# Transformer trunk: gated mixer, sparse attention, convolutional feed-forward, layer embeddings

A Trainium2 kernel in Tile, and a series of changes to it. Each change is traced through the code, then its result is given.

The trunk keeps eight [128, 512] residual tiles and adds the output of each mixer and feed-forward block to them; large products run as three float32r matmuls over high and low splits. The sparse-attention mixer walks 16 heads by six `UNITS`, 96 steps, tracing `scores` at a step, `probs` four steps later and `values` two steps after that. Side jobs (query stacks, compressed attention, embeddings, output projections) are mostly placed by `then`, which takes the first step where `fits` holds, and they run from `todo` after that step's `values`. Tensor, vector, scalar and GpSimd instructions of this loop are chained per engine by `in_source_order`. Data edges and pool slots (28 for `y`, 6 for `sc`, 4, 3 and 1 PSUM banks) supply the remaining order.

## The inputs

The reference program's inputs, by name, type and shape:

~~~text
x: float32 [1, 512, 1024]
p: float32 [2, 1, 512, 256]
ab_norm_g: float32 [1, 1024]
ab_w_in: float32 [1, 1024, 3080]
ab_conv_w: float32 [1, 4, 512]
ab_conv_b: float32 [1, 512]
ab_ret_norm_g: float32 [1, 512]
ab_ig_b: float32 [1, 4]
ab_fg_b: float32 [1, 4]
ab_m_norm_g: float32 [1, 512]
ab_w_out: float32 [1, 1024, 1024]
nsa_norm_g: float32 [1, 1024]
nsa_w_in: float32 [1, 1024, 1840]
nsa_q_norm_g: float32 [1, 64]
nsa_k_norm_g: float32 [1, 3, 64]
nsa_cmp_pos_k: float32 [1, 32, 64]
nsa_cmp_pos_v: float32 [1, 32, 64]
nsa_cmp_w1k: float32 [1, 2048, 256]
nsa_cmp_w2k: float32 [1, 256, 64]
nsa_cmp_w1v: float32 [1, 2048, 256]
nsa_cmp_w2v: float32 [1, 256, 64]
nsa_gate_b: float32 [1, 48]
nsa_w_out: float32 [1, 1024, 1024]
ffn_norm_g: float32 [2, 1024]
ffn_w_up: float32 [2, 1024, 5632]
ffn_conv_w: float32 [2, 3, 2816]
ffn_conv_b: float32 [2, 2816]
ffn_w_down: float32 [2, 2816, 1024]
ple_w: float32 [2, 256, 1024]
ple_norm_g: float32 [2, 1024]
ple_gate_norm_g: float32 [2, 1024]
ple_w_gate: float32 [2, 1024, 1024]
~~~

## The kernel

This version passes the check below. Parts that the changes do not touch are left out, as marked.

~~~python
from collections import defaultdict
from contextlib import ExitStack, contextmanager
import numpy as np
import concourse.bass as bass
import concourse.tile as tile
from concourse import mybir
from concourse._compat import with_exitstack
from concourse.masks import make_identity
F32 = mybir.dt.float32
F32R = mybir.dt.float32r
BF16 = mybir.dt.bfloat16
I32 = mybir.dt.int32
AF = mybir.ActivationFunctionType
ALU = mybir.AluOpType
AX = mybir.AxisListType.X
PSUM = bass.MemoryType.PSUM
P = 128
T = 512
NTT = T // P
D = 1024
KD = D // P
FF = 2816
NF = FF // P
PARTS = ((0, 8), (8, 16), (16, 22))
EPS = 1e-6
NEG = -1e30
OFF = (0, 512, 1024, 896)
SPAN = 1280
WARM = 10
LAG, VALUES_LAG, OUT_WAIT = 4, 2, 3
LAST_AT = (100, 102)
PACE, SLACK = 1800, {"T": 2500, "V": 1000, "S": 1000, "G": 1500}
EMBED_AT = (0, 1, 2, 6, 12, 17, 22, 27)
OUT_AT = (63, 67, 71, 75, 80, 86, 99, 103)
UNITS = ((3, (0,)), (3, (1,)), (2, (0,)), (2, (1,)), (1, (0, 1)), (0, (0, 1)))
BANKS = {"a": 4, "b": 3, "o": 1}
AHEAD = 500
C_AB, C_NSA, C_FFN, C_PLE, C_PLG = 0, 8, 16, 32, 48
C_FCW = 64
C_FCB = C_FCW + 2 * 3 * NF
C_ACW = C_FCB + 2 * NF
C_ACB = C_ACW + 4 * 4
C_IG = C_ACB + 4
C_FG = C_IG + 1
C_NGB = C_FG + 1
C_POS = C_NGB + 1
C_ABG = C_POS + 64
NCOL = C_ABG + 8
class Norm:
    def __init__(self):
        self.h, self.l = [], []
class Trunk:
    def __init__(self, ctx, tc, ins, out):
        self.tc, self.nc, self.I, self.out = tc, tc.nc, ins, out
        self.uid = 0
        self.turn = 0
        self.cycle = ("a",)
        self.lo_seq = "v"
        nc = self.nc
        self.const = ctx.enter_context(tc.tile_pool(name="const", bufs=1))
        self.wp = ctx.enter_context(tc.tile_pool(name="wp", bufs=3))
        self.yp = ctx.enter_context(tc.tile_pool(name="yp", bufs=28))
        self.scp = ctx.enter_context(tc.tile_pool(name="scp", bufs=6))
        self.tiny = ctx.enter_context(tc.tile_pool(name="tiny", bufs=4))
        self.pp = ctx.enter_context(tc.tile_pool(name="pp", bufs=2, space=PSUM))
        self.ones = self.const.tile([P, P], F32, name="ones")
        nc.gpsimd.memset(self.ones, 1.0)
        self.cols0 = self.const.tile([P, KD], F32, name="cols0")
        self.cols = self.const.tile([P, NCOL], F32, name="cols")
        self.hp = ctx.enter_context(tc.tile_pool(name="hp", bufs=1))
        self.dram = ctx.enter_context(tc.tile_pool(name="dram", bufs=1, space=bass.MemoryType.DRAM))
        self.ep = ctx.enter_context(tc.tile_pool(name="ep", bufs=1))
        self.h = [None] * KD
        self.ident = self.const.tile([P, P], F32, name="ident")
        make_identity(nc, self.ident)
        nc.scalar.activation(self.small(1), self.ones[:, 0:1], AF.Copy)
    def behind(self, *engines):
        traced = self.nc.cur_bb.bb.instructions
        stack = ExitStack()
        for e in engines:
            stack.enter_context(self.tc.issue_after(next(i for i in reversed(traced) if i.engine == e.engine)))
        return stack
    @contextmanager
    def in_source_order(self, *engines):
# ... lines 85 to 90 left out
        for i in traced[begin:]:
            if i.engine in kinds:
                if i.engine in ahead:
                    self.tc.add_manual_dep(i, ahead[i.engine].name, mybir.DependencyInfo(mybir.DependencyClass.NoSync, mybir.DependencyReason.DATA), reason="in_source_order")
                ahead[i.engine] = i
    def pair(self, k, dtype):
        return self.hp.tile([P, 2, T], dtype, name=self.nm("hp"), tag=f"hp{k}")
# ... lines 98 to 104 left out
    def slot(self, k, dtype=F32):
        return self.ep.tile([P, 2, T], dtype, name=self.nm("ep"), tag=f"ep{k}")
    def nm(self, s):
        self.uid += 1
        return f"{s}_{self.uid}"
    def col(self, c, p0=0, p1=P):
        return (self.cols0 if c < KD else self.cols)[p0:p1, c : c + 1]
    def ps(self, tag):
        return self.pp.tile([P, T], F32, name=self.nm("ps"), tag=tag, bufs=BANKS[tag])
    def bank(self):
        self.turn = (self.turn + 1) % len(self.cycle)
        return self.ps(self.cycle[self.turn])
    def sc(self):
        return self.scp.tile([P, T], F32, name=self.nm("sc"), tag="sc")
    def y(self):
        return self.yp.tile([P, T], F32R, name=self.nm("y"), tag="y")
    def small(self, n, p=P):
        return self.tiny.tile([p, n], F32, name=self.nm("tiny"), tag=f"t{n}")
    def split(self, hi, lo, src, eng=None):
        self.nc.scalar.activation(hi, src, AF.Copy)
        (eng or self.nc.vector).tensor_tensor(lo, src, hi.bitcast(F32), ALU.subtract)
    def load_late(self, src):
        raw = self.wp.tile([P, 1024], F32, name=self.nm("wr"), tag="wr")
        hi = self.wp.tile([P, 1024], F32R, name=self.nm("wh"), tag="wh")
        lo = self.wp.tile([P, 1024], F32R, name=self.nm("wl"), tag="wl")
# ... lines 130 to 132 left out
    def load(self, src, n=1024, cuts=1):
        nc = self.nc
        eng = {"v": nc.vector, "g": nc.gpsimd}[self.lo_seq[0]]
        self.lo_seq = self.lo_seq[1:] + self.lo_seq[0]
        raw = self.wp.tile([P, 1024], F32, name=self.nm("wr"), tag="wr")
        hi = self.wp.tile([P, 1024], F32R, name=self.nm("wh"), tag="wh")
        lo = self.wp.tile([P, 1024], F32R, name=self.nm("wl"), tag="wl")
        with self.tc.high_priority(offset=AHEAD):
            for c in range(cuts):
                s = slice(n // cuts * c, n // cuts * (c + 1))
                nc.sync.dma_start(raw[:, s], src[:, s])
                self.split(hi[:, s], lo[:, s], raw[:, s], eng)
        return hi, lo
    def mm3(self, out, ah, al, bh, bl, first, last):
        mm = self.nc.tensor.matmul
        mm(out, ah, bh, start=first, stop=False)
        mm(out, ah, bl, start=False, stop=False)
        mm(out, al, bh, start=False, stop=last)
    def packed(self, src):
        raw = self.wp.tile([P, 1024], F32, name=self.nm("wr"), tag="wr")
        w = self.wp.tile([P, 1024], F32R, name=self.nm("wh"), tag="wh").rearrange("p (k c m) -> p k c m", k=KD, c=2)
# ... lines 154 to 165 left out
    def packed_sum(self, ps):
        s = self.sc()
        self.nc.scalar.activation(s[0:64], ps[64:128], AF.Copy)
        self.nc.vector.tensor_tensor(s[0:64], s[0:64], ps[0:64], ALU.add)
        return s
    def rsqrt(self, x, n, p=P):
        y, root = self.rsqrt_parts(x, n, p)
        for f in root:
            f()
        return y
    def rsqrt_parts(self, x, n, p=P):
        nc = self.nc
        y = self.small(n, p)
        t = self.small(n, p)
        def seed():
            nc.vector.tensor_scalar(t.bitcast(I32), x.bitcast(I32), 1, None, ALU.logical_shift_right)
            nc.vector.tensor_scalar(y.bitcast(I32), t.bitcast(I32), -1, 0x5F3759DF, ALU.mult, ALU.add)
        def newton():
            nc.vector.tensor_tensor(t, y, y, ALU.mult)
            nc.vector.scalar_tensor_tensor(t, t, -0.5, x, ALU.mult, ALU.mult)
            nc.vector.scalar_tensor_tensor(y, t, 1.5, y, ALU.add, ALU.mult)
        return y, [seed] + [newton] * 3
    def acc_square(self, n, k, src):
        nc = self.nc
        if k == 0:
            n.acc = self.scp.tile([P, T], F32, name=self.nm("acc"), tag="acc", bufs=1)
# ... lines 192 to 197 left out
    def norm_step(self, n, c0, k):
        self.norm_parts(n, c0, k)
        self.acc_square(n, k, self.h[k])
# ... lines 201 to 208 left out
    def norm_in(self, c0):
        n = Norm()
        for k in range(KD):
            self.norm_step(n, c0, k)
        return n
    def norm_scale(self, n):
        self.norm_sum(n)
        self.norm_cast(n)
# ... lines 217 to 224 left out
    def spread(self, cols):
        pb = self.ps("b")
        for j in range(NTT):
            self.nc.tensor.transpose(pb[:, j * P : (j + 1) * P], cols[j].to_broadcast([P, P]), self.ident)
        return pb
    def norm_cast(self, n):
        n.b = self.scp.tile([P, T], F32, name=self.nm("rb"), tag="rb", bufs=2)
        self.nc.scalar.activation(n.b, self.spread([n.r[:, j : j + 1] for j in range(NTT)]), AF.Copy)
    def ws(self, src, n, w=None, cols=slice(0, T)):
        hi, lo = w or self.load(src)
        ps = self.bank()[:, cols]
# ... lines 236 to 240 left out
        def __init__(self, trunk, src, n, ts=range(NTT)):
            self.k, self.src, self.n, self.ts = trunk, src, n, ts
            self.ps = [trunk.bank() for _ in ts]
# ... lines 244 to 252 left out
    def tokens(self, src, n):
        t = self.Tokens(self, src, n)
        t.steps(0, 4)
        return t.ps
    def out_piece(self, src, half, m, oh, ol):
        if m % 2 == 0:
            self.wo = self.load(src[half, m // 2])
        self.out_add(m, self.out_products(self.wo, m, oh, ol))
    def out_products(self, w, m, oh, ol):
        hi, lo = w
        ps = self.bank()
        for k in range(4):
            s = slice((m % 2) * 512 + k * P, (m % 2) * 512 + (k + 1) * P)
            self.mm3(ps, hi[:, s], lo[:, s], oh[k], ol[k], k == 0, k == 3)
        return ps
    def out_add(self, m, ps):
        self.nc.vector.tensor_tensor(self.h[m], self.h[m], ps, ALU.add)
    def out_proj(self, src, half, oh, ol):
        for m in range(KD):
            self.out_piece(src, half, m, oh, ol)
    def ab_mixer(self):
        nc, I, tc = self.nc, self.I, self.tc
        with ExitStack() as ctx:
            ap = ctx.enter_context(tc.tile_pool(name="ab", bufs=1))
            warm = ap.tile([P, T], BF16, name="warm")
# ... lines 278 to 281 left out
            madd = ap.tile([P, P], F32, name="madd")
            nc.gpsimd.memset(madd, 0.0)
            nc.gpsimd.affine_select(madd, madd, pattern=[[1, P]], compare_op=ALU.is_ge, fill=-NEG, base=0, channel_multiplier=-1)
            pick = ap.tile([P, 4, 4], F32, name="pick")
            nc.gpsimd.memset(pick, 0.0)
            nc.gpsimd.affine_select(pick, pick, pattern=[[1, 4], [-1, 4]], compare_op=ALU.not_equal, fill=1.0, base=0, channel_multiplier=0)
            sel = ap.tile([P, 4, 4], F32R, name="sel")
            nc.scalar.activation(sel, pick, AF.Copy)
            gmd = self.dram.tile([4, T], F32, name="gmd")
            def conv_start(idx, place, ps):
                nc.vector.tensor_tensor(place, ps, n.b, ALU.mult)
                return place
            def mqk_tile():
                return ap.tile([P, T], F32R, name=self.nm("mqk"), tag="mqk", bufs=8)
# ... lines 296 to 306 left out
            def rot_tile(idx):
                tab = [ap.tile([P, T], F32, name=self.nm("tab"), tag="tab", bufs=3) for _ in range(2)]
# ... lines 309 to 320 left out
            def values(ps):
                vs = []
                for t in range(NTT):
                    v = ap.tile([P, 2, T], F32R, name=self.nm("v"), tag="v", bufs=4)
# ... lines 325 to 346 left out
            def s_tile():
                return ap.tile([P, 2, SPAN], F32R, name=self.nm("s"), tag="s", bufs=2)
# ... lines 349 to 394 left out
            def square(num):
                sq = self.sc()
                nc.scalar.activation(sq, num, AF.Square)
                return sq
            def square_sums(hd, sq, ss):
                pss = self.ps("b")
                for j in range(NTT):
                    nc.tensor.matmul(pss[:, 2 * j : 2 * j + 2], sq[:, j * P : (j + 1) * P], self.ones[:, 0:2], start=True, stop=True)
                nc.vector.tensor_copy(ss[:, hd::4], pss[:, 0:8:2])
# ... lines 404 to 409 left out
            def gated(num, g, gain, place):
                nc.vector.scalar_tensor_tensor(place, num, self.col(gain), g, ALU.mult, ALU.mult)
                return place
# ... lines 413 to 418 left out
            def forget_chain():
                gi, gf, ga = self.sc()[0:4], self.sc()[0:4], ap.tile([4, T], F32, name="ga")
# ... lines 421 to 438 left out
            def key_columns(gi):
                pt = self.ps("b")
                for j in range(NTT):
                    nc.tensor.transpose(pt[:, 4 * j : 4 * j + 4], gi[:, j * P : (j + 1) * P], self.ident[0:4, 0:4])
                nc.vector.tensor_copy(ae, pt[:, 0:16])
            ae = ap.tile([P, 16], F32, name="ae")
# ... lines 445 to 492 left out
            def ret_gate(hd):
                self.cycle = ("b", "o")
                return gate_tile(I["w_rg"][hd], AF.Silu)
            def ret_out(hd, s, g):
                num = attend(hd, s, rv)
                gated(num, g, C_ABG + hd, ru[hd])
                return square(num)
# ... lines 500 to 561 left out
            def first_out(m):
                self.out_piece(I["w_abo"], 0, m, [h for h, _ in ro], [l for _, l in ro])
# ... lines 564 to 581 left out
            def place(m):
                if m % 2 == 0:
                    self.both = self.slot(m // 2)
                return self.both[:, m % 2]
# ... lines 586 to 590 left out
    def nsa_mixer(self):
        nc, I, tc = self.nc, self.I, self.tc
        self.keep = self.dram.tile([D, T], F32, name="keep")
        for m in (0, 1, 4, 5):
            nc.sync.dma_start(self.keep[m * P : (m + 1) * P], self.h[m])
        with ExitStack() as ctx:
            np_ = ctx.enter_context(tc.tile_pool(name="nsa", bufs=1))
            identb = np_.tile([P, P], BF16, name="identb")
            nc.vector.tensor_copy(identb, self.ident)
            maskf = np_.tile([P, P], F32, name="maskf")
            nc.gpsimd.memset(maskf, 0.0)
            nc.gpsimd.affine_select(maskf, maskf, pattern=[[-1, P]], compare_op=ALU.is_ge, fill=NEG, base=0, channel_multiplier=1)
            maskb = np_.tile([P, P], BF16, name="maskb")
            nc.vector.tensor_copy(maskb, maskf)
            maskc = np_.tile([P, NTT, 32], F32, name="maskc")
# ... lines 606 to 608 left out
            valid = np_.tile([P, 1], F32, name="valid")
            nc.gpsimd.affine_select(valid, self.ones[:, 0:1], pattern=[[0, 1]], compare_op=ALU.is_ge, fill=0.0, base=-31, channel_multiplier=1)
            gains = np_.tile([P, 4, 64], F32, name="gains")
# ... lines 612 to 614 left out
            gate = np_.tile([P, NTT, 16, 3], F32, name="gate")
            kc = np_.tile([P, 2, 64], F32R, name="kc")
            vc = [np_.tile([P, 4, P], F32R, name=f"vc{g}") for g in range(2)]
            rows4 = np_.tile([P, 4], F32, name="rows4")
# ... lines 619 to 621 left out
            vv = [np_.tile([P, 2, 2, P], F32R, name=f"vv{t}") for t in range(NTT)]
            def pt_tile(shape):
                return np_.tile(shape, F32R, name=self.nm("pt"), tag="pt1", bufs=4)
# ... lines 625 to 672 left out
            def key_stack(t, kk):
                st = np_.tile([P, 2, 2, 3, 64], F32R, name=self.nm("st"), tag="p", bufs=2)
# ... lines 675 to 685 left out
            def blocks(which, hT):
                xf = np_.tile([P, 16, 64], F32, name=self.nm("xf"), tag="p", bufs=2)
# ... lines 688 to 726 left out
            def second(which, hh, hl):
                po = self.ps("o")
                for g in range(1 + which):
                    out = po[:, 64 * g : 64 * g + 64] if which else po[0:64, 0:64]
                    for q in range(2):
                        ws = slice(P * which + 64 * q, P * which + 64 * q + 64)
# ... lines 733 to 736 left out
            def cmp_keys(po):
                kr = self.sc()
                nc.scalar.activation(kr[0:64, 0:64], po[0:64, 0:64], AF.Copy)
                nc.vector.tensor_tensor(kr[0:64, 64:128], kr[0:64, 0:64], kr[0:64, 0:64], ALU.mult)
                ss = self.small(1)
                nc.vector.tensor_reduce(ss[0:64], kr[0:64, 64:128], AX, ALU.add)
                nc.vector.tensor_scalar(ss[0:64], ss[0:64], 1.0 / 64, EPS, ALU.mult, ALU.add)
                r = self.rsqrt(ss[0:64], 1, 64)
                nc.vector.scalar_tensor_tensor(kr[0:64, 64:128], kr[0:64, 0:64], r, gains[0:64, 1], ALU.mult, ALU.mult)
                st = np_.tile([64, 3, 64], F32R, name="stc")
                nc.scalar.activation(st[:, 1], kr[0:64, 64:128], AF.Copy)
                nc.vector.tensor_tensor(st[:, 2], kr[0:64, 64:128], st[:, 1].bitcast(F32), ALU.subtract)
                nc.vector.tensor_copy(st[:, 0], st[:, 2])
                return st
            def cmp_keys_t(st):
                pk = self.ps("b")
                for a in range(2):
                    src = st[:, 1 - a : 3 - a].bitcast(F32).rearrange("p a d -> p (a d)")
                    nc.tensor.transpose(pk[:, 64 * a : 64 * a + 64], src, self.ident[0:64, 0:64])
                nc.scalar.activation(kc.rearrange("p a n -> p (a n)"), pk[:, 0:P], AF.Copy)
            def cmp_values(po):
                tmp = self.sc()
                for g in range(2):
                    hi, lo = tmp[:, P * g : P * g + 64], tmp[:, P * g + 64 : P * g + P]
                    nc.scalar.activation(hi.bitcast(F32R), po[:, 64 * g : 64 * g + 64], AF.Copy)
                    nc.vector.tensor_tensor(lo, po[:, 64 * g : 64 * g + 64], hi, ALU.subtract)
                    both = tmp[:, P * g : P * g + P].unsqueeze(1).to_broadcast([P, 4, P])
                    nc.vector.tensor_tensor(vc[g], both, rows4.unsqueeze(2).to_broadcast([P, 4, P]), ALU.mult)
            def q_copy(ps, t0):
                both = self.slot(2 + t0 // 2)
                for i in range(2):
                    nc.scalar.activation(both[:, i], ps[i], AF.Copy, scale=n.r[:, t0 + i : t0 + i + 1])
                return both
            def q_sums(zq, ss, t, eng):
                z, sq = zq[t // 2][:, t % 2], []
                def squares():
                    sq.append(self.sc())
                    eng.tensor_tensor(sq[0], z, z, ALU.mult)
                return [squares, lambda: nc.vector.tensor_reduce(ss[:, 8 * t : 8 * t + 8], sq[0].rearrange("p (h d) -> p h d", h=8), AX, ALU.add)]
            def q_factor(ss):
                r, root = self.rsqrt_parts(ss, 32)
                mean = lambda: nc.vector.tensor_scalar(ss, ss, 1.0 / 64, EPS, ALU.mult, ALU.add)
                scale = lambda: nc.vector.tensor_scalar(r, r, 0.125, None, ALU.mult)
                return r, [mean] + root + [scale]
            def q_norm(zq, r, t, sts, eng):
                z = zq[t // 2][:, t % 2].rearrange("p (h d) -> p h d", h=8)
                halves = []
                sts.append(halves)
                def high():
                    halves.extend(self.y().rearrange("p (h a d) -> p h a d", h=4, a=2) for _ in range(2))
                    for c, st in enumerate(halves):
                        nc.scalar.activation(st[:, :, 0], z[:, 4 * c : 4 * c + 4], AF.Copy)
                def low():
                    for c, st in enumerate(halves):
                        eng.tensor_tensor(st[:, :, 1], z[:, 4 * c : 4 * c + 4], st[:, :, 0].bitcast(F32), ALU.subtract)
                return [lambda: eng.tensor_tensor(z, z, r[:, 8 * t : 8 * t + 8].unsqueeze(2).to_broadcast([P, 8, 64]), ALU.mult), high, low]
            def q_stack_t(sts, hd, tag):
                pk = self.ps(tag)
                for t in range(NTT):
                    nc.tensor.transpose(pk[:, t * P : (t + 1) * P], sts[t][hd % 8 // 4][:, hd % 4].bitcast(F32).rearrange("p a d -> p (a d)"), self.ident)
                return pk
            def q_stack_copy(hd, pk):
                q = self.y()
                if hd % 2:
                    nc.vector.tensor_copy(q, pk)
                else:
                    nc.scalar.activation(q, pk, AF.Copy)
                qs.append(q)
            class Compressed:
                def __init__(me, c, tag):
                    me.c, me.tag, me.ps, me.e, me.mx, me.sm = c, tag, {}, self.sc(), self.small(16), self.small(16)
                    me.e3 = me.e.rearrange("p (r n) -> p r n", n=32)
                def products(me, jp):
                    ps = me.ps[jp] = self.ps(me.tag).rearrange("p (j h a n) -> p j h a n", j=2, h=4, a=2)
                    g = slice(32 * (me.c // 2), 32 * (me.c // 2) + 32)
                    for jj in range(2):
                        j = 2 * jp + jj
                        for q in range(4):
                            nc.tensor.matmul(ps[:, jj, q], qs[4 * me.c + q][:, j * P : (j + 1) * P], kc[:, :, g], start=True, stop=True)
                def masked(me, jp):
                    js, ps = slice(2 * jp, 2 * jp + 2), me.ps[jp]
                    e4 = me.e.rearrange("p (j h n) -> p j h n", j=4, h=4)[:, js]
                    nc.vector.tensor_tensor(e4, ps[:, :, :, 0], maskc[:, js].unsqueeze(2).to_broadcast([P, 2, 4, 32]), ALU.add)
                    nc.vector.tensor_tensor(e4, e4, ps[:, :, :, 1], ALU.add)
                def maxima(me):
                    nc.vector.tensor_reduce(me.mx, me.e3, AX, ALU.max)
                def shift(me):
                    nc.gpsimd.tensor_tensor(me.e3, me.e3, me.mx.unsqueeze(2).to_broadcast([P, 16, 32]), ALU.subtract)
                def exp(me):
                    nc.scalar.activation(me.e, me.e, AF.Exp)
                def factors(me):
                    nc.vector.tensor_reduce(me.sm, me.e3, AX, ALU.add)
                    nc.vector.reciprocal(me.sm, me.sm)
                    sm3 = me.sm.rearrange("p (j h) -> p j h", j=4)
                    nc.vector.tensor_tensor(sm3, sm3, gate[:, :, 4 * me.c : 4 * me.c + 4, 0], ALU.mult)
                def scaled(me):
                    nc.gpsimd.tensor_tensor(me.e3, me.e3, me.sm.unsqueeze(2).to_broadcast([P, 16, 32]), ALU.mult)
                def turned(me):
                    me.pt = self.ps(me.tag)
                    for j in range(NTT):
                        nc.tensor.transpose(me.pt[:, j * P : (j + 1) * P], me.e[:, j * P : (j + 1) * P], self.ident)
                def high(me):
                    pcs[me.c] = [self.y(), self.y()]
                    nc.scalar.activation(pcs[me.c][0], me.pt, AF.Copy)
                def low(me):
                    nc.vector.tensor_tensor(pcs[me.c][1], me.pt, pcs[me.c][0].bitcast(F32), ALU.subtract)
            parts, unscaled = {}, []
            def scores(hd, j, bs):
                g, nb = hd // 8, len(bs)
                w = (j + 1) * P
                qt, br = qs[hd][:, j * P : w], slice(bs[0], bs[-1] + 1)
                nmx = np_.tile([P, nb], F32, name=self.nm("nmx"), tag=f"sm{nb}", bufs=4)
                if bs[0] == 0:
                    parts[j] = [np_.tile([P, 2], F32, name=self.nm("sm"), tag="sums", bufs=4), []]
                sm, prs = parts[j]
                pr = np_.tile([P, T], F32, name=self.nm("pr"), tag="pr", bufs=6)[:, 0 : nb * w].rearrange("p (b s) -> p b s", b=nb)
                s = self.ps("a")[:, 0 : nb * w].rearrange("p (b s) -> p b s", b=nb)
                nc.tensor.matmul(s, qt, kst[0][g][:, br, 0:w], start=True, stop=False)
                nc.tensor.matmul(s, qt, kst[1][g][:, br, 0:w], start=False, stop=False)
                nc.tensor.matmul(s[:, :, j * P : w], identb, maskb.unsqueeze(1).to_broadcast([P, nb, P]), start=False, stop=True)
                nc.vector.tensor_reduce(nmx, s, AX, ALU.max, negate=True)
                for b in range(nb):
                    nc.scalar.activation(pr[:, b], s[:, b], AF.Exp, bias=nmx[:, b : b + 1], accum_out=sm[:, bs[b] : bs[b] + 1])
                    prs.append(pr[:, b])
                if bs[-1] == 1:
                    unscaled.append((sm, prs, hd, j))
                return pr
            def scale(ended):
                for sm, prs, hd, j in ended:
                    nc.vector.reciprocal(sm, sm)
                    for b in range(2):
                        nc.gpsimd.tensor_scalar(prs[b], prs[b], sm[:, b : b + 1], gate[:, j, hd, 1 + b : 2 + b], ALU.mult, ALU.mult)
            def probs(hd, j, bs, pr):
                c, w = j // 2, (j + 1) * P
                first = bs[0] if c else 0
                if (hd, c, first) not in pts:
                    shape = [P, 1, 8, P] if c else [P, 2, 3, P]
                    tiles = [np_.tile(shape, F32R, name=self.nm("pt"), tag=f"pt{c}", bufs=4 if c else 2) for _ in range(2)]
                    for b in bs:
                        pts[hd, c, b] = tiles, 0 if c else b
                pt = self.ps("b")
                at = slice(j % 2, j % 2 + 2 * j + 1, 2) if c else slice(j, 2 * j + 1)
                for n in range(len(bs)):
                    for i in range(j + 1):
                        nc.tensor.transpose(pt[:, n * w + i * P : n * w + (i + 1) * P], pr[:, n, i * P : (i + 1) * P], self.ident)
                hi, lo = [x[:, :, at] for x in pts[hd, c, bs[0]][0]]
                src = pt[:, 0 : len(bs) * w].rearrange("p (b i s) -> p b i s", b=len(bs), i=j + 1)
                nc.scalar.activation(hi, src, AF.Copy)
                return lo, src, hi.bitcast(F32)
            def values(hd, c, bs):
                g, q = hd // 8, hd % 8
                last = c == 0
                if hd not in pos:
                    pos[hd] = self.ps("o")
                    ch, cl = pcs[hd // 4]
# ... lines 892 to 894 left out
                for b in bs:
                    for i in reversed(range(2 * c + 2)):
                        if i == 2 * c + 1:
                            at, cols = slice(7, 8) if c else slice(2, 3), slice(256 * c + P, 256 * c + 256)
                        else:
                            at, cols = slice(2 * i, 2 * i + 2), slice(256 * c, 256 * c + 256)
                        for part in (1, 0):
                            tiles, n = pts[hd, c, b]
                            src = tiles[part][:, n, at].rearrange("p a s -> p (a s)")
                            m = 64 if part else P
                            nc.tensor.matmul(po[0:m, cols], vv[i][:, b, g, 0:m], src, start=False, stop=last and b == 1 and i == 0 and part == 0)
                return last
            def out_copy(hd):
                if hd == 15:
# ... lines 909 to 919 left out
            def out_parts(hd):
                one, two = part[0], part[1]
                hi, lo = self.y(), self.y()
                outs[hd // 8][0].append(hi)
                outs[hd // 8][1].append(lo)
                if hd == 15:
                    return [
                        lambda: nc.vector.tensor_tensor(one[64:128], pos[hd][0:64], part[2][0:64], ALU.add),
                        lambda: nc.vector.tensor_tensor(one[0:64], one[0:64], two[0:64], ALU.add),
                        lambda: self.split(hi, lo, one),
                    ]
                return [
                    lambda: nc.gpsimd.tensor_tensor(one, one, two, ALU.add),
                    lambda: nc.gpsimd.tensor_copy(hi, one),
                    lambda: nc.gpsimd.tensor_tensor(lo, one, hi.bitcast(F32), ALU.subtract),
                ]
# ... lines 936 to 938 left out
            w2 = np_.tile([P, 2, 256], F32R, name="w2")
# ... lines 940 to 983 left out
            emb = self.Embed(self, 1, lambda m: self.y().bitcast(F32), self.dram.tile([D, T], F32, name="emb"))
            emb.inputs()
            ew = [self.load(I["w_ple"][1, 0])]
            seq = [(hd, *u) for hd in range(16) for u in UNITS]
            todo, load = defaultdict(list), {e: defaultdict(int) for e in "TVSG"}
            for step, (hd, j, bs) in enumerate(seq):
                n, w = len(bs), len(bs) * (j + 1)
                load["T"][step] += 110 * w + 60 * n
                load["V"][step] += 150 + 135 * w
                load["S"][step] += 350 * n + 107 * w
                load["T"][step + LAG] += 110 * w
                load["V"][step + LAG] += 150 + 135 * w
                load["S"][step + LAG] += 150 + 107 * w
                if bs[-1] == 1:
                    load["V"][step + 1] += 150
                    load["G"][step + 1] += 700 + 214 * (j + 1)
                if j % 2 == 0:
                    load["T"][step + LAG + VALUES_LAG] += 920 + 450 * (j == 2 and bs[0] == 0)
                if j == 0:
                    load["S"][step + LAG + VALUES_LAG + 1] += 600
            def fits(e, step, n):
                late = 0
                for k in range(step + 12):
                    late = max(0, late + load[e][k] + n * (k == step) - PACE)
                    if k >= step and late > SLACK[e]:
                        return False
                return True
            def then(step, *jobs):
                for e, n, f in jobs:
                    if f is None:
                        step += n
                        continue
                    while not fits(e, step, n):
                        step += 1
                    load[e][step] += n
                    todo[step].append(f)
                    step += 1
                return step
            def stack(sts, hd, s0):
                got = []
                copy = "VS"[hd % 2 == 0], 620, lambda: q_stack_copy(hd, got[0])
                last = then(s0, ("T", 440, lambda: got.append(q_stack_t(sts, hd, "b" if s0 < LAG else "a"))), copy)
                assert last <= 6 * hd, ("stack", hd, last)
                return last
            def comp_first(c, s0):
                got = {}
                x = lambda name, *a: lambda: getattr(got["x"], name)(*a)
                last = then(s0, ("T", 530, lambda: (got.update(x=Compressed(c, "a")), got["x"].products(0))))
                then(last, ("V", 840, x("masked", 0)))
                last = then(last, ("T", 530, x("products", 1)), ("V", 840, x("masked", 1)))
                last = comp_last(got, last, ("V", 680, x("maxima")), ("G", 1050, x("shift")), ("", 1, None))
                assert last <= 24 * c + LAG + VALUES_LAG + 2, (c, last)
            def comp_last(got, s0, *jobs):
                x = lambda name: lambda: getattr(got["x"], name)()
                last = then(s0, *jobs, ("S", 630, x("exp")), ("V", 1100, x("factors")), ("G", 1050, x("scaled")), ("", 2, None), ("T", 440, x("turned")), ("S", 600, x("high")), ("V", 690, x("low")))
                return last
            def late(step, src, use):
                got = []
                todo[max(step - 8, 0)].append(lambda: got.extend(self.load_late(src)))
                then(max(step - 6, 2), ("S", 1060, lambda: got[1]()), ("G", 1500, lambda: got[2]()))
                todo[step].append(lambda: use(got[0]))
            def embed(m, s0):
                got = []
                then(s0, ("T", 1360, lambda: got.append(emb.products(m, ew[m // 4]))), ("S", 600, lambda: emb.keep(m, got[0])))
            def out_first(m, s0):
                got = []
                then(s0, ("T", 2720, lambda: got.append(self.out_products(wo[m // 2], m, *outs[0]))), ("V", 690, lambda: self.out_add(m, got[0])))
            wo = {}
            for step, e, n, f in ((0, "S", 630, comp.exp), (1, "V", 1100, comp.factors), (2, "G", 1050, comp.scaled), (4, "T", 440, comp.turned), (5, "S", 600, comp.high), (6, "V", 690, comp.low)):
                load[e][step] += n
                todo[step].append(f)
            comp_first(1, max(stack(sts, 4 + i, 2 + 2 * i) for i in range(4)) + 1)
            ss1 = self.small(32)
            r1, root1 = q_factor(ss1)
            last = 0
            for t in range(NTT):
                a, b = q_sums(zq, ss1, t, nc.gpsimd)
                last = max(last, then(3 + t, ("G", 1050, a), ("V", 690, b)))
            for k in (0, 4, 7):
                last = then(last, ("V", 600, lambda k=k: [f() for f in root1[k : k + (4 if k == 0 else 3)]]))
            for t in range(NTT):
                a, b, c = q_norm(zq, r1, t, sts1, nc.gpsimd)
                ready_at = then(last + t, ("G", 1050, a), ("S", 800, b), ("G", 1300, c))
            comp_first(2, max(stack(sts1, 8 + i, ready_at + 1 + i) for i in range(4)))
            comp_first(3, max(stack(sts1, 12 + i, 52 + 2 * i) for i in range(4)) + 1)
            late(EMBED_AT[4], I["w_ple"][1, 1], lambda w: ew.append(w))
            for i in range(4):
                late(OUT_AT[2 * i], I["w_nso"][0, i], lambda w, i=i: wo.update({i: w}))
            for i in range(2):
                late(LAST_AT[i], I["w_nso"][1, i], lambda w, i=i: wo.update({4 + i: w}))
            for m in range(KD):
                embed(m, EMBED_AT[m])
                out_first(m, OUT_AT[m])
            todo[51].append(lambda: self.fetch(self.keep, (0, 2)))
            live, ready, done = {}, defaultdict(list), []
            with self.in_source_order(nc.tensor, nc.vector, nc.scalar, nc.gpsimd):
                for step in range(len(seq) + 40):
                    lows, sums = [], done[:]
                    done.clear()
                    for hd in sums:
                        out_copy(hd)
                    if 0 <= step - LAG < len(seq):
                        hd, j, bs = seq[step - LAG]
                        lows = probs(hd, j, bs, live.pop(step - LAG))
                        if j % 2 == 0:
                            ready[step + VALUES_LAG].append((hd, j // 2, bs))
                    ended = unscaled[:]
                    unscaled.clear()
                    if step < len(seq):
                        live[step] = scores(*seq[step])
                    scale(ended)
                    if sums == [15]:
                        for f in out_parts(15):
                            f()
                    if lows:
                        nc.vector.tensor_tensor(*lows, ALU.subtract)
                    for hd, c, bs in ready.pop(step, ()):
                        if values(hd, c, bs):
                            done.append(hd)
                            if hd % 2 and hd < 15:
                                todo[step + OUT_WAIT].append(lambda step=step, hd=hd: then(step + OUT_WAIT + 1, *zip("GGG", (1290, 620, 1290), out_parts(hd))))
                    for f in todo.pop(step, ()):
                        f()
            assert not todo and not ready
            self.lo_seq = "v"
            for m in range(KD):
                if m % 2 == 0:
                    if m // 2 + 4 not in wo:
                        with self.behind(nc.scalar, nc.vector):
                            wo[m // 2 + 4] = self.load(I["w_nso"][1, m // 2])
                self.out_add(m, self.out_products(wo[m // 2 + 4], m, *outs[1]))
        return emb
    def ffn(self, i, e):
        nc, I, tc = self.nc, self.I, self.tc
        with ExitStack() as ctx:
            fp = ctx.enter_context(tc.tile_pool(name=f"ffn{i}", bufs=1))
            n = self.norm_in(C_FFN + 8 * i)
            gt = {}
            def mm_up(f):
                self.cycle = ("a", "b")
                return self.ws(I["w_up"][i, f], n), self.ws(I["w_up"][i, NF + f], n)
            def act_up(f, pa, pb):
                a = fp.tile([P, T], F32, name=self.nm("a"), tag="a", bufs=3)
                nc.vector.tensor_tensor(a, pa, n.b, ALU.mult)
                c = self.sc()
                cw = C_FCW + 3 * NF * i + 3 * f
                nc.scalar.activation(c, a, AF.Identity, scale=self.col(cw + 2), bias=self.col(C_FCB + NF * i + f))
                nc.vector.scalar_tensor_tensor(c[:, 1:], a[:, 0 : T - 1], self.col(cw + 1), c[:, 1:], ALU.mult, ALU.add)
                nc.vector.scalar_tensor_tensor(c[:, 2:], a[:, 0 : T - 2], self.col(cw), c[:, 2:], ALU.mult, ALU.add)
                nc.scalar.activation(c, c, AF.Gelu_apprx_tanh)
                nc.gpsimd.tensor_tensor(c, c, n.b, ALU.mult)
                nc.vector.tensor_tensor(c, pb, c, ALU.mult)
                hi = fp.tile([P, T], F32R, name=self.nm("gh"), tag="g", bufs=22)
                lo = fp.tile([P, T], F32R, name=self.nm("gl"), tag="g", bufs=22)
                self.split(hi, lo, c)
                gt[f] = (hi, lo)
            def down(part):
                f0, f1 = PARTS[part]
                for m in range(KD):
                    hi, lo = self.load(I["w_down"][i, m, :, f0 * P : f1 * P], (f1 - f0) * P)
                    ps = self.bank()
                    for f in range(f0, f1):
                        s = slice((f - f0) * P, (f - f0 + 1) * P)
                        self.mm3(ps, hi[:, s], lo[:, s], gt[f][0], gt[f][1], f == f0, f == f1 - 1)
                    nc.vector.tensor_tensor(self.h[m], self.h[m], ps, ALU.add)
            first = mm_up(0)
            e.back()
            self.norm_scale(n)
            act_up(0, *first)
            part = 0
            for f in range(1, NF):
                act_up(f, *mm_up(f))
                e.later(f - 1)
                if f == PARTS[part][1]:
                    down(part)
                    part += 1
            down(part)
            self.cycle = ("a",)
    class Embed:
        def __init__(self, trunk, i, place, away=None):
            self.k, self.i, self.place, self.away = trunk, i, place, away
            self.n, self.e = Norm(), []
        def step(self, m):
            if m == 0:
                self.inputs()
            if m % 4 == 0:
                self.w = self.k.load(self.k.I["w_ple"][self.i, m // 4])
            self.keep(m, self.products(m, self.w))
        def inputs(self):
            self.p = [x.rearrange("p (k t) -> p k t", k=2) for x in self.k.load(self.k.I["pT"][self.i])]
        def products(self, m, w):
            ps = self.k.bank()
            for k in range(2):
                s = slice(((m % 4) * 2 + k) * P, ((m % 4) * 2 + k + 1) * P)
                self.k.mm3(ps, w[0][:, s], w[1][:, s], self.p[0][:, k], self.p[1][:, k], k == 0, k == 1)
            return ps
# ... lines 1180 to 1191 left out
        def later(self, i):
# ... lines 1193 to 1197 left out
            elif i <= 2 * KD:
                e = self.e[i - KD - 1]
                tr.nc.gpsimd.tensor_tensor(e, e, self.n.b, ALU.mult)
    def ple_gate(self, i, e, last):
        nc, I = self.nc, self.I
        n = self.norm_in(C_PLG + 8 * i)
# ... lines 1204 to 1227 left out
def _blocks(w):
    k, n = w.shape
    return w.reshape(k // P, P, n // P, P).transpose(2, 1, 0, 3).reshape(n // P, P, k)
def _rows(w):
    return w.reshape(4, 2, P, 512).transpose(0, 2, 1, 3).reshape(4, P, 1024)
def _thin(w):
    return w.reshape(KD, P, -1).transpose(1, 0, 2).reshape(P, -1)
def _halves(w):
    return w.reshape(2, 4, P, 4, 2, P).transpose(0, 3, 2, 4, 1, 5).reshape(2, 4, P, 1024)
# ... lines 1237 to 1306 left out
def kernel(**inputs):
# ... lines 1308 to 1311 left out
    ins = {k[3:-5]: nc.dram_tensor(k, x.shape, mybir.dt.from_np(x.dtype), kind="ExternalInput").ap() for k, x in arrays.items()}
    out = nc.dram_tensor("out_0_dram", (D, T), F32, kind="ExternalOutput").ap()
# ... lines 1314 to 1318 left out
~~~

## The check

Each version is built for the chip and then run in the instruction-level simulator with its race detector on. The run must end, and the outputs must be finite and agree with the reference within bounds. A version can fail by a data race (a PSUM bank conflict among them), a semaphore race, a deadlock, NaN or inf, wrong values, a read of memory that it has not written, or a refusal by the build. The simulator fills memory that was never written with NaN and refuses most reads of bytes that still belong to an earlier tile. Tile gives a tile its slot at its first write; tiles of one tag take their slots in the order in which the code first writes them, while other ready work may be reordered; a deadlock over slots is found when the kernel is built.

## Change 1, to the kernel above

~~~diff
--- before.py
+++ after.py
@@ -1063,14 +1063,16 @@
                 last = then(last, ("V", 600, lambda k=k: [f() for f in root1[k : k + (4 if k == 0 else 3)]]))
             for t in range(NTT):
                 a, b, c = q_norm(zq, r1, t, sts1, nc.gpsimd)
-                ready_at = then(last + t, ("G", 1050, a), ("S", 800, b), ("G", 1300, c))
-            comp_first(2, max(stack(sts1, 8 + i, ready_at + 1 + i) for i in range(4)))
-            comp_first(3, max(stack(sts1, 12 + i, 52 + 2 * i) for i in range(4)) + 1)
+                ready_at = then(last + 2 * t, ("G", 1050, a), ("S", 800, b), ("G", 1300, c))
+            for i in range(4):
+                stack(sts1, 8 + i, ready_at + 2 * i)
+            comp_first(2, ready_at + 8)
+            for i in range(4):
+                stack(sts1, 12 + i, 52 + 2 * i)
+            comp_first(3, 61)
             late(EMBED_AT[4], I["w_ple"][1, 1], lambda w: ew.append(w))
             for i in range(4):
                 late(OUT_AT[2 * i], I["w_nso"][0, i], lambda w, i=i: wo.update({i: w}))
-            for i in range(2):
-                late(LAST_AT[i], I["w_nso"][1, i], lambda w, i=i: wo.update({4 + i: w}))
             for m in range(KD):
                 embed(m, EMBED_AT[m])
                 out_first(m, OUT_AT[m])
~~~

The change spaces the second-half q_norm chains and their stacks two steps apart, starts comp_first(2) at ready_at + 8 and comp_first(3) at step 61, and drops the two LAST_AT loads. Two things are to be checked: whether qs holds all four heads, in head order, before each Compressed.products reads them, and whether every sts1 low part is traced before the first q_stack_t that transposes it.

`then` places each job at the first step where `fits` holds. Walking the printed loads, heads 4 to 7 copy at steps 3, 5, 7 and 9, before the products at 11. `root1` leaves `last` at 24 and the fourth q_norm chain ends at 33, so `ready_at` is 34. Heads 8 to 11 transpose at 34, 36, 38 and 40 and copy at 35, 37, 39 and 41; `comp_first(2, ready_at + 8)` starts at 42. Heads 12 to 15 copy at 53, 55, 57 and 59, before 61. So `qs` is complete and in head order at each read. For c = 2 `last` is 56, exactly the assertion's bound of 48 + 4 + 2 + 2.

`sts.append(halves)` runs when `q_norm` is called, so `sts1[t]` is token tile t. The four low jobs land at steps 26, 29, 32 and 33. The first `q_stack_t` on `sts1` is at 34, so all eight low parts are traced before it.

With keys 4 and 5 no longer put into `wo`, the closing loop's `not in wo` test is true for them, as it already was for 6 and 7, and the loop loads all four blocks itself.

Verdict: it passes the check.

Result: the version passed the check.

## Change 2, to the kernel above

~~~diff
--- before.py
+++ after.py
@@ -788,7 +788,7 @@
                         nc.scalar.activation(st[:, :, 0], z[:, 4 * c : 4 * c + 4], AF.Copy)
                 def low():
                     for c, st in enumerate(halves):
-                        eng.tensor_tensor(st[:, :, 1], z[:, 4 * c : 4 * c + 4], st[:, :, 0].bitcast(F32), ALU.subtract)
+                        nc.vector.tensor_tensor(st[:, :, 1], z[:, 4 * c : 4 * c + 4], st[:, :, 0].bitcast(F32), ALU.subtract)
                 return [lambda: eng.tensor_tensor(z, z, r[:, 8 * t : 8 * t + 8].unsqueeze(2).to_broadcast([P, 8, 64]), ALU.mult), high, low]
             def q_stack_t(sts, hd, tag):
                 pk = self.ps(tag)
@@ -797,10 +797,7 @@
                 return pk
             def q_stack_copy(hd, pk):
                 q = self.y()
-                if hd % 2:
-                    nc.vector.tensor_copy(q, pk)
-                else:
-                    nc.scalar.activation(q, pk, AF.Copy)
+                nc.scalar.activation(q, pk, AF.Copy)
                 qs.append(q)
             class Compressed:
                 def __init__(me, c, tag):
~~~

The change issues the low subtraction of q_norm on nc.vector whatever eng is, and makes every q_stack_copy a scalar activation, leaving the step plan as it was. Two things are to be checked: whether each low on nc.vector follows the high that writes st[:, :, 0] without a cycle through in_source_order, and whether the scalar copies into q keep PSUM and y slots being released in time.

`q_norm` returns the multiply, `high` and `low`, and `then` advances at least one step after each job. The scalar activation that writes `st[:, :, 0]` is therefore traced in an earlier step than the vector subtraction that reads it, and the multiply of `z` earlier still. `in_source_order` links each instruction to the one before it on the same engine. Data edges and chain edges thus both run from earlier to later in the trace, and a cycle would need one running back.

`load` still books odd copies on "V", so every step stays where it was. Heads 8 to 11 transpose at steps 35 to 38 and copy at 36 to 39; in a shared step the copy was appended to `todo` before the next transpose. In trace order the stacks therefore hold one "a" bank of four at a time, and each copy reads transposes of the step before. ScalarE may read PSUM, as the Trainium skill's PSUM page states. `q = self.y()` is still first written by that copy, and `low` writes a tile that `high` already placed, so no `y` first write or last read moves in the trace.

Verdict: it passes the check.

Result: the version passed the check.

## Change 3, to the kernel above

~~~diff
--- before.py
+++ after.py
@@ -768,11 +768,11 @@
                     nc.scalar.activation(both[:, i], ps[i], AF.Copy, scale=n.r[:, t0 + i : t0 + i + 1])
                 return both
             def q_sums(zq, ss, t, eng):
-                z, sq = zq[t // 2][:, t % 2], []
-                def squares():
-                    sq.append(self.sc())
-                    eng.tensor_tensor(sq[0], z, z, ALU.mult)
-                return [squares, lambda: nc.vector.tensor_reduce(ss[:, 8 * t : 8 * t + 8], sq[0].rearrange("p (h d) -> p h d", h=8), AX, ALU.add)]
+                z, sq = zq[t // 2][:, t % 2], self.sc()
+                return [
+                    lambda: eng.tensor_tensor(sq, z, z, ALU.mult),
+                    lambda: nc.vector.tensor_reduce(ss[:, 8 * t : 8 * t + 8], sq.rearrange("p (h d) -> p h d", h=8), AX, ALU.add),
+                ]
             def q_factor(ss):
                 r, root = self.rsqrt_parts(ss, 32)
                 mean = lambda: nc.vector.tensor_scalar(ss, ss, 1.0 / 64, EPS, ALU.mult, ALU.add)
@@ -780,10 +780,9 @@
                 return r, [mean] + root + [scale]
             def q_norm(zq, r, t, sts, eng):
                 z = zq[t // 2][:, t % 2].rearrange("p (h d) -> p h d", h=8)
-                halves = []
+                halves = [self.y().rearrange("p (h a d) -> p h a d", h=4, a=2) for _ in range(2)]
                 sts.append(halves)
                 def high():
-                    halves.extend(self.y().rearrange("p (h a d) -> p h a d", h=4, a=2) for _ in range(2))
                     for c, st in enumerate(halves):
                         nc.scalar.activation(st[:, :, 0], z[:, 4 * c : 4 * c + 4], AF.Copy)
                 def low():
~~~

The change moves the tile() calls for sq in q_sums and for halves in q_norm from the deferred jobs to the moment the job lists are built. Two things are to be checked: whether the sc and y slots are still taken in an order that every waiting first write can satisfy, and whether each deferred job and q_stack_t refers to its own token tile's sq and halves.

A slot is given at a tile's first write, and the first write of `sq` is still the deferred multiply. By the printed loads those multiplies land on steps 3, 4, 5 and 6 and their reductions on 4, 7, 15 and 19, so in trace order at most three `sq` tiles hold one of the six `sc` slots together. The `halves` tiles are still first written inside `high`, two per job, at steps 25, 26, 29 and 32. The eight tiles named while the lists are built hold no `y` slot until then. The order of first writes within each tag is the order of the jobs, which did not move, so the same tiles wait for the same releases; only the counter in `nm` advances earlier.

Each `q_sums` call has its own frame, and both lambdas close over that frame's `sq`, the multiply also over its `z`; rebinding `a, b` in the loop leaves the function objects in `todo` untouched. Each `q_norm` call makes its own list, and `high`, `low` and `sts.append(halves)` all use that one object. `q_stack_t` indexes `sts[t]`, and the calls are made in token order, so token t reads its own halves.

Verdict: it passes the check.

Result: the version passed the check.

## Change 4, on top of change 1

~~~diff
--- before.py
+++ after.py
@@ -28,10 +28,9 @@
 SPAN = 1280
 WARM = 10
 LAG, VALUES_LAG, OUT_WAIT = 4, 2, 3
-LAST_AT = (100, 102)
 PACE, SLACK = 1800, {"T": 2500, "V": 1000, "S": 1000, "G": 1500}
 EMBED_AT = (0, 1, 2, 6, 12, 17, 22, 27)
-OUT_AT = (63, 67, 71, 75, 80, 86, 99, 103)
+OUT_AT = (60, 65, 70, 75, 80, 85, 99, 103)
 UNITS = ((3, (0,)), (3, (1,)), (2, (0,)), (2, (1,)), (1, (0, 1)), (0, (0, 1)))
 BANKS = {"a": 4, "b": 3, "o": 1}
 AHEAD = 500
@@ -840,14 +839,16 @@
                     nc.scalar.activation(pcs[me.c][0], me.pt, AF.Copy)
                 def low(me):
                     nc.vector.tensor_tensor(pcs[me.c][1], me.pt, pcs[me.c][0].bitcast(F32), ALU.subtract)
-            parts, unscaled = {}, []
+            parts, unscaled, ended = {}, [], []
             def scores(hd, j, bs):
                 g, nb = hd // 8, len(bs)
                 w = (j + 1) * P
                 qt, br = qs[hd][:, j * P : w], slice(bs[0], bs[-1] + 1)
                 nmx = np_.tile([P, nb], F32, name=self.nm("nmx"), tag=f"sm{nb}", bufs=4)
                 if bs[0] == 0:
-                    parts[j] = [np_.tile([P, 2], F32, name=self.nm("sm"), tag="sums", bufs=4), []]
+                    if j:
+                        parts["sm"] = np_.tile([P, 4], F32, name=self.nm("sm"), tag="sums", bufs=4)
+                    parts[j] = parts["sm"][:, 0:2] if j else parts["sm"][:, 2:4], []
                 sm, prs = parts[j]
                 pr = np_.tile([P, T], F32, name=self.nm("pr"), tag="pr", bufs=6)[:, 0 : nb * w].rearrange("p (b s) -> p b s", b=nb)
                 s = self.ps("a")[:, 0 : nb * w].rearrange("p (b s) -> p b s", b=nb)
@@ -860,12 +861,16 @@
                     prs.append(pr[:, b])
                 if bs[-1] == 1:
                     unscaled.append((sm, prs, hd, j))
+                    if j != 1:
+                        ended.append((sm if j else parts["sm"], unscaled[:]))
+                        unscaled.clear()
                 return pr
             def scale(ended):
-                for sm, prs, hd, j in ended:
-                    nc.vector.reciprocal(sm, sm)
-                    for b in range(2):
-                        nc.gpsimd.tensor_scalar(prs[b], prs[b], sm[:, b : b + 1], gate[:, j, hd, 1 + b : 2 + b], ALU.mult, ALU.mult)
+                for whole, tiles in ended:
+                    nc.vector.reciprocal(whole, whole)
+                    for sm, prs, hd, j in tiles:
+                        for b in range(2):
+                            nc.gpsimd.tensor_scalar(prs[b], prs[b], sm[:, b : b + 1], gate[:, j, hd, 1 + b : 2 + b], ALU.mult, ALU.mult)
             def probs(hd, j, bs, pr):
                 c, w = j // 2, (j + 1) * P
                 first = bs[0] if c else 0
@@ -1022,9 +1027,8 @@
             def stack(sts, hd, s0):
                 got = []
                 copy = "VS"[hd % 2 == 0], 620, lambda: q_stack_copy(hd, got[0])
-                last = then(s0, ("T", 440, lambda: got.append(q_stack_t(sts, hd, "b" if s0 < LAG else "a"))), copy)
+                last = then(s0, ("T", 440, lambda: got.append(q_stack_t(sts, hd, "a"))), copy)
                 assert last <= 6 * hd, ("stack", hd, last)
-                return last
             def comp_first(c, s0):
                 got = {}
                 x = lambda name, *a: lambda: getattr(got["x"], name)(*a)
@@ -1049,16 +1053,18 @@
                 got = []
                 then(s0, ("T", 2720, lambda: got.append(self.out_products(wo[m // 2], m, *outs[0]))), ("V", 690, lambda: self.out_add(m, got[0])))
             wo = {}
-            for step, e, n, f in ((0, "S", 630, comp.exp), (1, "V", 1100, comp.factors), (2, "G", 1050, comp.scaled), (4, "T", 440, comp.turned), (5, "S", 600, comp.high), (6, "V", 690, comp.low)):
+            for step, e, n, f in ((1, "V", 1100, comp.factors), (2, "G", 1050, comp.scaled), (4, "T", 440, comp.turned), (5, "S", 600, comp.high), (6, "V", 690, comp.low)):
                 load[e][step] += n
                 todo[step].append(f)
-            comp_first(1, max(stack(sts, 4 + i, 2 + 2 * i) for i in range(4)) + 1)
+            for i in range(4):
+                stack(sts, 4 + i, 2 + 2 * i)
+            comp_first(1, 11)
             ss1 = self.small(32)
             r1, root1 = q_factor(ss1)
             last = 0
             for t in range(NTT):
                 a, b = q_sums(zq, ss1, t, nc.gpsimd)
-                last = max(last, then(3 + t, ("G", 1050, a), ("V", 690, b)))
+                last = max(last, then(5 + 2 * t, ("G", 1050, a), ("V", 690, b)))
             for k in (0, 4, 7):
                 last = then(last, ("V", 600, lambda k=k: [f() for f in root1[k : k + (4 if k == 0 else 3)]]))
             for t in range(NTT):
@@ -1089,11 +1095,11 @@
                         lows = probs(hd, j, bs, live.pop(step - LAG))
                         if j % 2 == 0:
                             ready[step + VALUES_LAG].append((hd, j // 2, bs))
-                    ended = unscaled[:]
-                    unscaled.clear()
+                    before = ended[:]
+                    ended.clear()
                     if step < len(seq):
                         live[step] = scores(*seq[step])
-                    scale(ended)
+                    scale(before)
                     if sums == [15]:
                         for f in out_parts(15):
                             f()
@@ -1110,10 +1116,9 @@
             self.lo_seq = "v"
             for m in range(KD):
                 if m % 2 == 0:
-                    if m // 2 + 4 not in wo:
-                        with self.behind(nc.scalar, nc.vector):
-                            wo[m // 2 + 4] = self.load(I["w_nso"][1, m // 2])
-                self.out_add(m, self.out_products(wo[m // 2 + 4], m, *outs[1]))
+                    with self.behind(nc.scalar, nc.vector):
+                        self.wo = self.load(I["w_nso"][1, m // 2])
+                self.out_add(m, self.out_products(self.wo, m, *outs[1]))
         return emb
     def ffn(self, i, e):
         nc, I, tc = self.nc, self.I, self.tc
~~~

The change shares one sums tile between units j = 1 and j = 0 under one reciprocal, retimes several jobs, rewrites the first comp job list, and loads the last w_nso blocks after the loop. Two things are to be checked: whether every column is written before reciprocal and each pr is scaled before probs reads it, and whether comp.e holds exponentials when comp.factors sums it.

`UNITS` runs j = 3, 2, 1, 0, and only j != 0 allocates, so j = 0 takes columns 2:4 of the tile whose columns 0:2 j = 1 filled one step earlier. `ended` receives that pair only after j = 0, so the whole-tile reciprocal at step 6·hd + 6 covers four written columns. The j = 1 `pr` is scaled there and read by `probs` at 6·hd + 8. This place holds.

The job list now opens with `comp.factors` at step 1; `comp.exp`, which the version it starts from traced at step 0, is gone. `me.e` therefore still holds the differences left by `shift`. `valid` is zero for 31 rows (`base=-31`), which see no compressed block. There all 32 entries round to -1e30, the maximum is the same, and each difference is 0. The sum is 0, and `nc.vector.reciprocal(me.sm, me.sm)` writes inf for those rows in each of four heads.

A second fault comes later: at step 60 `out_first(0, 60)` reads head 7's low tile, whose `out_parts` jobs land on 57, 58 and 60, behind it in `todo[60]`. Step 1 is met first.

Verdict: it produces NaN or inf.

Result: the version produced NaN or inf.

~~~text
NonfiniteError: tiny_1036_6073 has 124 nonfinite elements, 6.0546875%
~~~

## Change 5, to the kernel above

~~~diff
--- before.py
+++ after.py
@@ -1069,8 +1069,6 @@
             late(EMBED_AT[4], I["w_ple"][1, 1], lambda w: ew.append(w))
             for i in range(4):
                 late(OUT_AT[2 * i], I["w_nso"][0, i], lambda w, i=i: wo.update({i: w}))
-            for i in range(2):
-                late(LAST_AT[i], I["w_nso"][1, i], lambda w, i=i: wo.update({4 + i: w}))
             for m in range(KD):
                 embed(m, EMBED_AT[m])
                 out_first(m, OUT_AT[m])
@@ -1106,12 +1104,7 @@
                         f()
             assert not todo and not ready
             self.lo_seq = "v"
-            for m in range(KD):
-                if m % 2 == 0:
-                    if m // 2 + 4 not in wo:
-                        with self.behind(nc.scalar, nc.vector):
-                            wo[m // 2 + 4] = self.load(I["w_nso"][1, m // 2])
-                self.out_add(m, self.out_products(wo[m // 2 + 4], m, *outs[1]))
+            self.out_proj(I["w_nso"], 1, *outs[1])
         return emb
     def ffn(self, i, e):
         nc, I, tc = self.nc, self.I, self.tc
~~~

The change removes the two LAST_AT loads and replaces the closing loop, with its self.behind block, by self.out_proj on the second half of w_nso. Two things are to be checked: whether the high-priority splits in self.load can take wr, wh and wl slots without blocking scalar or vector work that frees them, and whether out_proj pairs the same weight blocks with outs[1].

`load` draws on `wr`, `wh` and `wl`, three slots each, given at first write and in code order within a tag. The loop's last weights, `wo[0]` to `wo[3]`, precede the four closing blocks in every tag, so no loop tile waits for a slot that a closing block holds. The first closing block reuses a slot of `wo[1]`, read by m = 2 and 3; the next two reuse those of `wo[2]` and `wo[3]`; the fourth waits for the first, read by m = 0 and 1 of `out_proj`. A slot comes from the free pool, so the readers of the old tile are ordered ahead of the split that takes it, high priority or not. Those loop readers use no closing block. No circle forms.

`out_piece` loads `src[half, m // 2]` on even m with half = 1, which is `I["w_nso"][1, m // 2]`, the block the removed loop used, and keeps it for the odd m. `out_products` pairs columns `(m % 2) * 512 + k * P` with `oh[k]`, `ol[k]`. `out_parts` appended heads 9, 11, 13 and 15 to `outs[1]` in that order, so k = 0 to 3 meet the same rows.

Verdict: it passes the check.

Result: the version passed the check.

## Change 6, to the kernel above

~~~diff
--- before.py
+++ after.py
@@ -1031,11 +1031,10 @@
                 last = then(s0, ("T", 530, lambda: (got.update(x=Compressed(c, "a")), got["x"].products(0))))
                 then(last, ("V", 840, x("masked", 0)))
                 last = then(last, ("T", 530, x("products", 1)), ("V", 840, x("masked", 1)))
-                last = comp_last(got, last, ("V", 680, x("maxima")), ("G", 1050, x("shift")), ("", 1, None))
-                assert last <= 24 * c + LAG + VALUES_LAG + 2, (c, last)
+                comp_last(got, last, ("V", 680, x("maxima")), ("G", 1050, x("shift")))
             def comp_last(got, s0, *jobs):
                 x = lambda name: lambda: getattr(got["x"], name)()
-                last = then(s0, *jobs, ("S", 630, x("exp")), ("V", 1100, x("factors")), ("G", 1050, x("scaled")), ("", 2, None), ("T", 440, x("turned")), ("S", 600, x("high")), ("V", 690, x("low")))
+                last = then(s0, *jobs, ("S", 630, x("exp")), ("V", 1100, x("factors")), ("G", 1050, x("scaled")), ("T", 440, x("turned")), ("S", 600, x("high")), ("V", 690, x("low")))
                 return last
             def late(step, src, use):
                 got = []
@@ -1049,10 +1048,10 @@
                 got = []
                 then(s0, ("T", 2720, lambda: got.append(self.out_products(wo[m // 2], m, *outs[0]))), ("V", 690, lambda: self.out_add(m, got[0])))
             wo = {}
-            for step, e, n, f in ((0, "S", 630, comp.exp), (1, "V", 1100, comp.factors), (2, "G", 1050, comp.scaled), (4, "T", 440, comp.turned), (5, "S", 600, comp.high), (6, "V", 690, comp.low)):
-                load[e][step] += n
-                todo[step].append(f)
-            comp_first(1, max(stack(sts, 4 + i, 2 + 2 * i) for i in range(4)) + 1)
+            comp_last({"x": comp}, 1)
+            for i in range(4):
+                stack(sts, 4 + i, 2 + 2 * i)
+            comp_first(1, 11)
             ss1 = self.small(32)
             r1, root1 = q_factor(ss1)
             last = 0
~~~

The change removes the empty gaps and the deadline assertion from the compressed job chains, schedules comp through comp_last from step 1, and starts comp_first(1) at step 11. Two things are to be checked: whether pcs[c] is complete before values of head 4 * c reads it, and whether qs[4] to qs[7] are appended before the products of comp_first(1, 11) run.

Head 4 * c reaches `values` first through unit (2, (0,)) of step 24c + 2, hence at 24c + 2 + `LAG` + `VALUES_LAG`: steps 8, 32, 56 and 80. In a step, `values` is traced before the `todo` jobs. From step 1, `comp_last` places exp, factors, scaled, turned, high and low on 1, 2, 3, 4, 5 and 6; the largest backlog that a job meets at its own step is 292 on "S" at step 5, inside its slack of 1000. So `pcs[0]` is complete at 6, before 8. The same walk over the printed loads puts the low parts of c = 1, 2 and 3 at 21, 51 and 71, before 32, 56 and 80. The gaps only spaced jobs: `turned` reads the `me.e` that `scaled` wrote, and that data edge orders tensor after GpSimd.

The stacks of heads 4 to 7 transpose at 2, 4, 6 and 8, and their copies land at 3 (S), 5 (V), 7 (S) and 9 (V), since `fits` holds at the first try each time. `qs.append(q)` runs in those jobs, in head order. `comp_first(1, 11)` runs `products(0)` at 11 and `products(1)` at 12, when `qs[4]` to `qs[7]` exist.

Verdict: it passes the check.

Result: the version passed the check.

## Change 7, to the kernel above

~~~diff
--- before.py
+++ after.py
@@ -840,14 +840,16 @@
                     nc.scalar.activation(pcs[me.c][0], me.pt, AF.Copy)
                 def low(me):
                     nc.vector.tensor_tensor(pcs[me.c][1], me.pt, pcs[me.c][0].bitcast(F32), ALU.subtract)
-            parts, unscaled = {}, []
+            parts, unscaled, ended = {}, [], []
             def scores(hd, j, bs):
                 g, nb = hd // 8, len(bs)
                 w = (j + 1) * P
                 qt, br = qs[hd][:, j * P : w], slice(bs[0], bs[-1] + 1)
                 nmx = np_.tile([P, nb], F32, name=self.nm("nmx"), tag=f"sm{nb}", bufs=4)
                 if bs[0] == 0:
-                    parts[j] = [np_.tile([P, 2], F32, name=self.nm("sm"), tag="sums", bufs=4), []]
+                    if j:
+                        parts["sm"] = np_.tile([P, 4], F32, name=self.nm("sm"), tag="sums", bufs=4)
+                    parts[j] = parts["sm"][:, 0:2] if j else parts["sm"][:, 2:4], []
                 sm, prs = parts[j]
                 pr = np_.tile([P, T], F32, name=self.nm("pr"), tag="pr", bufs=6)[:, 0 : nb * w].rearrange("p (b s) -> p b s", b=nb)
                 s = self.ps("a")[:, 0 : nb * w].rearrange("p (b s) -> p b s", b=nb)
~~~

The change gives unit j = 0 columns 2:4 of the four-column sums tile allocated for j = 1, while scale and the main loop stay as printed. Two things are to be checked: whether parts["sm"] is still the same head's j = 1 tile when j = 0 takes its slice, and whether each reciprocal in scale covers only columns already written and inverts each once.

`UNITS` ends with (1, (0, 1)) and (0, (0, 1)), so in each head the step after j = 1 is j = 0. A new tile is made only under `bs[0] == 0` with j nonzero, that is at units (3, (0,)), (2, (0,)) and (1, (0, 1)). No new sums tile is made between j = 1 at step 6·hd + 4 and j = 0 at 6·hd + 5, so `parts["sm"]` is that head's j = 1 tile, and the next head replaces it only at 6·hd + 6 with its own j = 3.

`scale` still takes one unit at a time and inverts that unit's two-column slice. For j = 1 both columns 0:2 are written by `accum_out` at 6·hd + 4 and inverted at 6·hd + 5. For j = 0 columns 2:4 are written at 6·hd + 5 and inverted at 6·hd + 6. For j = 3 and 2 column 0 comes from the (0,) unit and column 1 from the (1,) unit, which alone appends to `unscaled`. The slices are disjoint and each j of a head enters `unscaled` once, so each of these columns is inverted once after its write. Columns 2:4 of the j = 3 and 2 tiles are never read.

Verdict: it passes the check.

Result: the version passed the check.
